# Deferring the wait for the block-result store to the following leg, with a semaphore that outlives the per-leg clear

A Trainium2 kernel in raw Bass, reviewed for correctness before it was run.

## The reference

~~~python
import math
import jax, jax.numpy as jnp
from jax import lax
import numpy as np
D_MODEL = 1024
BATCH = 1
SEQ = 512
DEPTH = 2
CHUNK = 64
RMS_EPS = 1e-6
SSM_GROUP = 16
SSM_WIDTH = D_MODEL // 4
SSM_GROUPS = SSM_WIDTH // SSM_GROUP
SSM_STATE = 64
GMLP_HEADS = 4
GMLP_HEAD_DIM = 64
GMLP_WIDTH = GMLP_HEADS * GMLP_HEAD_DIM
GMLP_BLOCK = 128
ATT_HEADS = 8
ATT_HEAD_DIM = 64
ATT_WIDTH = ATT_HEADS * ATT_HEAD_DIM
KV_RANK = 128
IDX_HEADS = 4
IDX_DIM = 64
TOPK_MAX = 256
Q_BLOCK = 128
MIX_WIDTH = SSM_WIDTH + GMLP_WIDTH + ATT_WIDTH
IN_SIZES = (SSM_WIDTH, GMLP_WIDTH, GMLP_WIDTH, ATT_WIDTH, KV_RANK, IDX_HEADS * IDX_DIM, IDX_DIM, IDX_HEADS)
IN_WIDTH = sum(IN_SIZES)
IN_SPLITS = [sum(IN_SIZES[:i + 1]) for i in range(len(IN_SIZES) - 1)]
PEER_HEADS = 8
PEER_KEY_DIM = 128
PEER_N_KEYS = 128
PEER_N_EXPERTS = PEER_N_KEYS * PEER_N_KEYS
PEER_TOPK = 16
PEER_TOKEN_BLOCK = 128
kernel_name = "hybrid_s5_gmlp_dsa_peer_adaln"
def rms_norm(x, g):
    xf = x.astype(jnp.float32)
    y = xf * lax.rsqrt(jnp.mean(xf * xf, axis=-1, keepdims=True) + RMS_EPS)
    return (y * g.astype(jnp.float32)).astype(x.dtype)
def ssm_mixer(u, a_re_log, a_im, b_re, b_im, c_re, c_im, d_skip, log_dt, w_glu, b_glu):
    f32 = jnp.float32
    Bsz, L, _ = u.shape
    uf = u.astype(f32)
    ug = uf.reshape(Bsz, L, SSM_GROUPS, SSM_GROUP)
    lam_re = -jnp.exp(a_re_log.astype(f32))
    lam_im = a_im.astype(f32)
    dt = jnp.exp(log_dt.astype(f32))[:, None]
    mag = jnp.exp(lam_re * dt)
    abar_re = mag * jnp.cos(lam_im * dt)
    abar_im = mag * jnp.sin(lam_im * dt)
    den = lam_re * lam_re + lam_im * lam_im
    p = abar_re - 1.0
    q = abar_im
    f_re = (p * lam_re + q * lam_im) / den
    f_im = (q * lam_re - p * lam_im) / den
    br = b_re.astype(f32)
    bi = b_im.astype(f32)
    bb_re = f_re[..., None] * br - f_im[..., None] * bi
    bb_im = f_re[..., None] * bi + f_im[..., None] * br
    bu_re = jnp.einsum('gph,blgh->blgp', bb_re, ug)
    bu_im = jnp.einsum('gph,blgh->blgp', bb_im, ug)
    a_re_t = jnp.broadcast_to(abar_re, bu_re.shape)
    a_im_t = jnp.broadcast_to(abar_im, bu_re.shape)
    def combine(left, right):
        a1r, a1i, b1r, b1i = left
        a2r, a2i, b2r, b2i = right
        return (a1r * a2r - a1i * a2i,
                a1r * a2i + a1i * a2r,
                a2r * b1r - a2i * b1i + b2r,
                a2r * b1i + a2i * b1r + b2i)
    _, _, s_re, s_im = lax.associative_scan(combine, (a_re_t, a_im_t, bu_re, bu_im), axis=1)
    y = (jnp.einsum('ghp,blgp->blgh', c_re.astype(f32), s_re)
         - jnp.einsum('ghp,blgp->blgh', c_im.astype(f32), s_im))
    y = y.reshape(Bsz, L, SSM_WIDTH) + d_skip.astype(f32) * uf
    yg = jax.nn.gelu(y)
    out = yg * jax.nn.sigmoid(yg @ w_glu.astype(f32) + b_glu.astype(f32))
    return out.astype(u.dtype)
def gmlp_mixer(u, v, w_sp, b_sp):
    Bsz, L, _ = u.shape
    nb = L // GMLP_BLOCK
    vf = v.reshape(Bsz, nb, GMLP_BLOCK, GMLP_HEADS, GMLP_HEAD_DIM).astype(jnp.float32)
    mu = jnp.mean(vf, axis=-1, keepdims=True)
    var = jnp.mean(jnp.square(vf - mu), axis=-1, keepdims=True)
    vn = ((vf - mu) * lax.rsqrt(var + RMS_EPS)).astype(v.dtype)
    chunk_id = jnp.arange(GMLP_BLOCK) // CHUNK
    mask = chunk_id[:, None] >= chunk_id[None, :]
    w = jnp.where(mask[None], w_sp, 0.0)
    mixed = jnp.einsum('hts,bnshd->bnthd', w, vn) + b_sp.T[None, None, :, :, None]
    out = u.reshape(Bsz, nb, GMLP_BLOCK, GMLP_HEADS, GMLP_HEAD_DIM) * mixed
    return out.reshape(Bsz, L, GMLP_WIDTH)
def dsa_mixer(q, c_kv, q_idx, k_idx, w_idx, w_uk, w_uv):
    f32 = jnp.float32
    Bsz, L = q.shape[0], q.shape[1]
    topk = min(TOPK_MAX, L // 4)
    nqb = L // Q_BLOCK
    slopes = jnp.exp2(-8.0 * (jnp.arange(ATT_HEADS, dtype=f32) + 1.0) / ATT_HEADS)
    q_abs = jnp.einsum('blhd,hdr->blhr', q, w_uk) * (ATT_HEAD_DIM ** -0.5)
    w_scaled = w_idx * (IDX_HEADS ** -0.5)
    key_chunk = jnp.arange(L) // CHUNK
    b_ix = jnp.arange(Bsz)[:, None, None]
    def to_blocks(a):
        return jnp.moveaxis(a.reshape((Bsz, nqb, Q_BLOCK) + a.shape[2:]), 1, 0)
    def block_fn(args):
        qa, qi, wi, qpos = args
        s = jnp.einsum('bthd,bsd->bths', qi, k_idx) * (IDX_DIM ** -0.5)
        score = jnp.einsum('bth,bths->bts', wi, jax.nn.relu(s)).astype(f32)
        adm = key_chunk[None, :] <= (qpos // CHUNK)[:, None]
        score = jnp.where(adm[None], score, -jnp.inf)
        sel_score, sel = lax.top_k(score, topk)
        valid = jnp.isfinite(sel_score)
        kv = c_kv[b_ix, sel]
        logits = jnp.einsum('bthr,btkr->bthk', qa, kv).astype(f32)
        dist = jnp.abs(qpos[None, :, None] - sel).astype(f32)
        logits = logits - slopes[None, None, :, None] * dist[:, :, None, :]
        logits = jnp.where(valid[:, :, None, :], logits, -jnp.inf)
        probs = jax.nn.softmax(logits, axis=-1).astype(kv.dtype)
        return jnp.einsum('bthk,btkr->bthr', probs, kv)
    qpos_blocks = jnp.arange(L).reshape(nqb, Q_BLOCK)
    o = lax.map(block_fn, (to_blocks(q_abs), to_blocks(q_idx), to_blocks(w_scaled), qpos_blocks))
    o = jnp.moveaxis(o, 0, 1).reshape(Bsz, L, ATT_HEADS, KV_RANK)
    out = jnp.einsum('blhr,hrd->blhd', o, w_uv)
    return out.reshape(Bsz, L, ATT_WIDTH)
def peer_ffn(h, w_q, sub_k1, sub_k2, peer_u, peer_v):
    f32 = jnp.float32
    Bsz, L, D = h.shape
    half = PEER_KEY_DIM // 2
    q = (h @ w_q).reshape(Bsz, L, PEER_HEADS, 2, half)
    s1 = jnp.einsum('blhd,nd->blhn', q[..., 0, :], sub_k1).astype(f32)
    s2 = jnp.einsum('blhd,nd->blhn', q[..., 1, :], sub_k2).astype(f32)
    v1, i1 = lax.top_k(s1, PEER_TOPK)
    v2, i2 = lax.top_k(s2, PEER_TOPK)
    ncand = PEER_TOPK * PEER_TOPK
    cand = (v1[..., :, None] + v2[..., None, :]).reshape(Bsz, L, PEER_HEADS, ncand)
    cand_idx = (i1[..., :, None] * PEER_N_KEYS + i2[..., None, :]).reshape(Bsz, L, PEER_HEADS, ncand)
    top_s, pos = lax.top_k(cand, PEER_TOPK)
    experts = jnp.take_along_axis(cand_idx, pos, axis=-1)
    gates = jax.nn.softmax(top_s, axis=-1).astype(h.dtype)
    n_tok = Bsz * L
    nb = n_tok // PEER_TOKEN_BLOCK
    hk = PEER_HEADS * PEER_TOPK
    hb = h.reshape(nb, PEER_TOKEN_BLOCK, D)
    eb = experts.reshape(nb, PEER_TOKEN_BLOCK, hk)
    gb = gates.reshape(nb, PEER_TOKEN_BLOCK, hk)
    def block_fn(args):
        hx, e, g = args
        act = jax.nn.gelu(jnp.einsum('tkd,td->tk', peer_u[e], hx))
        return jnp.einsum('tk,tkd->td', g * act, peer_v[e])
    out = lax.map(block_fn, (hb, eb, gb))
    return out.reshape(Bsz, L, D)
def setup_inputs(seed: int = 0) -> dict:
    key = jax.random.key(seed)
    ks = iter(jax.random.split(key, 40))
    D = D_MODEL
    NL = DEPTH
    def nrm(shape, scale):
        return jax.random.normal(next(ks), shape, jnp.float32) * scale
    x = nrm((BATCH, SEQ, D), 1.0)
    c = nrm((BATCH, D), 1.0)
    norm1_g = 1.0 + nrm((NL, D), 0.02)
    norm2_g = 1.0 + nrm((NL, D), 0.02)
    w_mod = nrm((NL, D, 6 * D), 0.5 * D ** -0.5)
    b_mod = nrm((NL, 6 * D), 0.02)
    w_in = nrm((NL, D, IN_WIDTH), D ** -0.5)
    ssm_a_re_log = math.log(0.5) + nrm((NL, SSM_GROUPS, SSM_STATE), 0.01)
    ssm_a_im = math.pi * jnp.arange(SSM_STATE, dtype=jnp.float32)[None, None, :] + nrm((NL, SSM_GROUPS, SSM_STATE), 0.01)
    ssm_b_re = nrm((NL, SSM_GROUPS, SSM_STATE, SSM_GROUP), (2 * SSM_GROUP) ** -0.5)
    ssm_b_im = nrm((NL, SSM_GROUPS, SSM_STATE, SSM_GROUP), (2 * SSM_GROUP) ** -0.5)
    ssm_c_re = nrm((NL, SSM_GROUPS, SSM_GROUP, SSM_STATE), 2.0 * SSM_STATE ** -0.5)
    ssm_c_im = nrm((NL, SSM_GROUPS, SSM_GROUP, SSM_STATE), 2.0 * SSM_STATE ** -0.5)
    ssm_d = nrm((NL, SSM_WIDTH), 0.5)
    ssm_log_dt = jax.random.uniform(next(ks), (NL, SSM_GROUPS), jnp.float32, math.log(1e-3), math.log(1e-1))
    ssm_w_glu = nrm((NL, SSM_WIDTH, SSM_WIDTH), SSM_WIDTH ** -0.5)
    ssm_b_glu = nrm((NL, SSM_WIDTH), 0.02)
    gmlp_w_sp = nrm((NL, GMLP_HEADS, GMLP_BLOCK, GMLP_BLOCK), 0.05)
    gmlp_b_sp = 1.0 + nrm((NL, GMLP_HEADS, GMLP_BLOCK), 0.02)
    kv_norm_g = 1.0 + nrm((NL, KV_RANK), 0.02)
    w_uk = nrm((NL, ATT_HEADS, ATT_HEAD_DIM, KV_RANK), KV_RANK ** -0.5)
    w_uv = nrm((NL, ATT_HEADS, KV_RANK, ATT_HEAD_DIM), KV_RANK ** -0.5)
    w_out = nrm((NL, MIX_WIDTH, D), MIX_WIDTH ** -0.5)
    peer_w_q = nrm((NL, D, PEER_HEADS * PEER_KEY_DIM), D ** -0.5)
    peer_k1 = nrm((NL, PEER_N_KEYS, PEER_KEY_DIM // 2), (PEER_KEY_DIM // 2) ** -0.5)
    peer_k2 = nrm((NL, PEER_N_KEYS, PEER_KEY_DIM // 2), (PEER_KEY_DIM // 2) ** -0.5)
    peer_u = nrm((NL, PEER_N_EXPERTS, D), D ** -0.5)
    peer_v = nrm((NL, PEER_N_EXPERTS, D), 0.3)
    final_g = 1.0 + nrm((D,), 0.02)
    return {"x": x, "c": c, "norm1_g": norm1_g, "norm2_g": norm2_g, "w_mod": w_mod, "b_mod": b_mod,
            "w_in": w_in, "ssm_a_re_log": ssm_a_re_log, "ssm_a_im": ssm_a_im, "ssm_b_re": ssm_b_re,
            "ssm_b_im": ssm_b_im, "ssm_c_re": ssm_c_re, "ssm_c_im": ssm_c_im, "ssm_d": ssm_d,
            "ssm_log_dt": ssm_log_dt, "ssm_w_glu": ssm_w_glu, "ssm_b_glu": ssm_b_glu,
            "gmlp_w_sp": gmlp_w_sp, "gmlp_b_sp": gmlp_b_sp, "kv_norm_g": kv_norm_g, "w_uk": w_uk,
            "w_uv": w_uv, "w_out": w_out, "peer_w_q": peer_w_q, "peer_k1": peer_k1, "peer_k2": peer_k2,
            "peer_u": peer_u, "peer_v": peer_v, "final_g": final_g}
def reference(x, c, norm1_g, norm2_g, w_mod, b_mod, w_in, ssm_a_re_log, ssm_a_im, ssm_b_re, ssm_b_im,
              ssm_c_re, ssm_c_im, ssm_d, ssm_log_dt, ssm_w_glu, ssm_b_glu, gmlp_w_sp, gmlp_b_sp,
              kv_norm_g, w_uk, w_uv, w_out, peer_w_q, peer_k1, peer_k2, peer_u, peer_v, final_g):
    Bsz, L, _ = x.shape
    c_act = jax.nn.silu(c)
    for l in range(DEPTH):
        mod = c_act @ w_mod[l] + b_mod[l]
        sh1, sc1, g1, sh2, sc2, g2 = jnp.split(mod[:, None, :], 6, axis=-1)
        h = rms_norm(x, norm1_g[l]) * (1.0 + sc1) + sh1
        proj = h @ w_in[l]
        u_a, u_b, v_b, q, ckv, qi, ki, wi = jnp.split(proj, IN_SPLITS, axis=-1)
        y_a = ssm_mixer(u_a, ssm_a_re_log[l], ssm_a_im[l], ssm_b_re[l], ssm_b_im[l], ssm_c_re[l],
                        ssm_c_im[l], ssm_d[l], ssm_log_dt[l], ssm_w_glu[l], ssm_b_glu[l])
        y_b = gmlp_mixer(u_b, v_b, gmlp_w_sp[l], gmlp_b_sp[l])
        y_c = dsa_mixer(q.reshape(Bsz, L, ATT_HEADS, ATT_HEAD_DIM), rms_norm(ckv, kv_norm_g[l]),
                        qi.reshape(Bsz, L, IDX_HEADS, IDX_DIM), ki, wi, w_uk[l], w_uv[l])
        mix = jnp.concatenate([y_a, y_b, y_c], axis=-1)
        x = x + g1 * (mix @ w_out[l])
        h = rms_norm(x, norm2_g[l]) * (1.0 + sc2) + sh2
        x = x + g2 * peer_ffn(h, peer_w_q[l], peer_k1[l], peer_k2[l], peer_u[l], peer_v[l])
    return rms_norm(x, final_g)
_drawn_inputs = setup_inputs
def setup_inputs(seed=0):
    import zlib
    import numpy as np
    out = dict(_drawn_inputs(seed))
    spreads = {}
    factors = {'norm2_g': 4.541,
     'ssm_a_re_log': 64.0,
     'ssm_a_im': 3.188,
     'ssm_b_re': 3.951,
     'ssm_b_im': 4.426,
     'ssm_c_re': 11.869,
     'ssm_c_im': 10.66,
     'ssm_log_dt': 3.597,
     'ssm_w_glu': 5.136,
     'ssm_b_glu': 24.69,
     'gmlp_b_sp': 7.116,
     'kv_norm_g': 7.329,
     'final_g': 19.527}
    for name, (base, spread) in spreads.items():
        noise = np.random.default_rng([zlib.crc32(name.encode()), seed]).standard_normal(out[name].shape)
        drawn = base * np.exp(spread * noise) if base else spread * noise
        out[name] = __import__('jax').numpy.asarray(drawn.astype(out[name].dtype))
    for name, factor in factors.items():
        out[name] = (out[name] * factor).astype(out[name].dtype)
    return out
~~~

## The kernel before

This version passed the check below.

Parts that the change does not touch are left out, as marked.

~~~python
import math
from contextlib import ExitStack
import concourse.bass as bass
from concourse import mybir
F32 = mybir.dt.float32
I32 = mybir.dt.int32
U32 = mybir.dt.uint32
ALU = mybir.AluOpType
ACT = mybir.ActivationFunctionType
AXX = mybir.AxisListType.X
D = 1024
T = 128
SEQ = 512
NB = SEQ // T
DEPTH = 2
KT = D // 128
EPS = 1e-6
IN_W = 1732
AH, AHD, RANK = 8, 64, 128
IH = 4
TOPK = 128
PH, PK, NKEY = 8, 16, 128
HK = PH * PK
NEXP = NKEY * NKEY
NR = 8
GB = 2
NBAT = HK // GB
AHEAD = NR // GB
LEAD = 2
ND = 4
MOD_EARLY = 9
NEG = -1e30
GONE = -3e38
GELU_A, GELU_S = 0.044715, math.sqrt(2.0 / math.pi)
C_V, C_Q, C_CKV, C_QI, C_KI, C_WI = 512, 768, 1280, 1408, 1664, 1728
GROUPS = [(0, 512), (512, 512), (1024, 512), (1536, IN_W - 1536)]
SHIFT1, SCALE1, GATE1, SHIFT2, SCALE2, GATE2 = range(6)
PACE = {
    "start": [4], "projected": [8, 10, 12, 14], "states": [16], "gated": [18],
    "picked": [20 + (r + 1) * 3 // 4 for r in range(16)],
    "heads": [32 + (h + 1) * 3 // 2 for h in range(8)],
    "values": [45], "x1": [47], "h2": [49], "queries": [51, 52],
    "routing": [54, 55, 57, 58, 60, 62],
}
PACE_FIRST = dict(
    PACE, mod=[3, 4, 5, 6, 7, 8, 9, 10, 10, 22, 25, 28], prepared=[3, 5, 6, 7, 8, 9, 9, 10, 10, 10], start=[10],
    projected=[10, 11, 13, 14])
def is_first(b):
    return isinstance(b, int) and b == 0
def upto(b, stage, i=0):
    return (PACE_FIRST if is_first(b) else PACE)[stage][i]
NAMES = """x_in ss1 h_ready hT_ps hT_sb proj_ps proj_sb ki_cached bu_ps bu_used prods y_ps glu_in glu_th
yg_ready z_ps z_th vn_ready ckvn_ready g_ps mix_ready ckvT_ps ckv_cached sc_ps relu_sb qa_ps qa_sb
lg_ps lg_used nmax exp_done p_ready pt_ps pt_sb o_ps o_sb yc_ps yc_sb out_ps x1_ready ss2 h2_ready
h2T_ps h2T_sb pq_ps pq_sb s_ps top_ready gexp routed chain act_pre act_th w_ready diag_ready dots
mixed xn_ready x_stored x1_loaded x1_saved cc_exp crep_ready e_ready e_ps mod_ps mod_sb gained b_loaded params scored gain2_in c_loaded w_l0 w_l1
gain_in state_re""".split()
def build(nc, A, out):
    ctx = ExitStack()
    with ctx:
        def sb(name, cols, dt=F32, rows=128):
            return ctx.enter_context(nc.sbuf_tensor(name, [rows, cols], dt))
        def ps(name, cols):
            return ctx.enter_context(nc.psum_tensor(name, [128, cols], F32))
        ringU = [sb(f"ringU{i}", D) for i in range(NR)]
        ringV = [sb(f"ringV{i}", D) for i in range(NR)]
        wring = [sb(f"wring{i}", KT * 512) for i in range(2)]
        modb = sb("modb", 6 * D)
        wk = sb("wk", 4 * D)
        xs, hh, hT = sb("xs", D), sb("hh", D), sb("hT", D)
        mixT = sb("mixT", D)
        pr = sb("pr", 3 * 512 + 260)
        h2g, g2g = sb("h2g", D), sb("g2g", D)
        cosT, sinT = sb("cosT", D), sb("sinT", D)
        BBre, BBim = sb("BBre", 256), sb("BBim", 256)
        CCre, nCre, nCim = sb("CCre", 256), sb("nCre", 256), sb("nCim", 256)
        wglu, wuk, wuv, wsT = sb("wglu", 512), sb("wuk", 512), sb("wuv", 512), sb("wsT", 512)
        kT, kvg, bsp = sb("kT", 128), sb("kvg", 128), sb("bsp", 512, rows=1)
        ckv_all, ckvT_all, kiT_all = sb("ckv_all", 512), sb("ckvT_all", 512), sb("kiT_all", 512)
        nd0 = sb("nd0", 512)
        ident = sb("ident", 128)
        diag = sb("diag", ND * 128)
        ones = sb("ones", 128, rows=1)
# ... lines 84 to 87 left out
        m8 = sb("m8", 8)
        sm = pr[:, 0:40 * 8]
        iota16 = sb("iota16", 16)
        cols = sb("cols", 64)
        it = sb("it", 16, I32)
        state = sb("state", 16)
        abat, atmp = sb("abat", 2 * GB), sb("atmp", 2 * GB)
        wbat = sb("wbat", 2 * GB)
        py = ps("py", D)
        pj = [ps("pj0", 512), ps("pj1", 512)]
        pw = ps("pw", 4 * 512)
        x_mid = nc.dram_tensor("x_mid", [SEQ, D], F32, kind="Internal").ap()
        x_mix = nc.dram_tensor("x_mix", [SEQ, D], F32, kind="Internal").ap()
        ux = A["peer_u"].rearrange("l e d -> (l e) d")
        vx = A["peer_v"].rearrange("l e d -> (l e) d")
        def col(i, n=1):
            return cols[:, i:i + n]
        SS1, RS1, SS2, RS2, B128, LIMP, PCOL, HALF, ODD = range(9)
        V5, R5, MU, DEN, NM, RD, WSC, DSK, BGH, CACT, EVEN = 9, 14, 19, 23, 31, 39, 47, 51, 53, 55, 63
        S = {n: ctx.enter_context(nc.semaphore(n)) for n in NAMES}
        nums = sorted(s.num for s in S.values())
        assert nums == list(range(nums[0], nums[0] + len(nums)))
        arrive = ctx.enter_context(nc.semaphore("arrive"))
        go = {e: ctx.enter_context(nc.semaphore("go_" + e)) for e in ("pool", "act", "pe", "dve")}
        landU = [ctx.enter_context(nc.semaphore(f"landU{i}")) for i in range(NR)]
        landV = [ctx.enter_context(nc.semaphore(f"landV{i}")) for i in range(NR)]
        consts = ctx.enter_context(nc.semaphore("consts"))
        LAND = 16 * HK // NR
        NPAR = 33
        def meet(eng, name):
            eng.drain().then_inc(arrive, 1)
            eng.wait_ge(go[name], 1)
            eng.sem_inc(go[name], -1)
        def legs(eng, leg):
            leg(0, 0, True, None, 0)
            with eng.Fori(1, NB) as b:
                leg(0, b, True, (0, b - 1), (b - 1) * LAND)
            leg(1, 0, True, (0, NB - 1), (NB - 1) * LAND)
            with eng.Fori(1, NB) as b:
                leg(1, b, True, (1, b - 1), (b + (NB - 1)) * LAND)
            leg(1, 0, False, (1, NB - 1), (2 * NB - 1) * LAND)
        def parameter_loads(eng, l):
            npar = [0]
            def par(dst, src):
                eng.dma_start(dst, src, allow_slow_non_contiguous=True).then_inc(S["params"], 16)
                npar[0] += 1
            for gg in range(2):
                lo = 64 * gg
                for j in range(2):
                    for i, name in ((0, "ssm_a_re_log"), (1, "ssm_a_im")):
                        par(sm[lo:lo + 64, i * 8:(i + 1) * 8].rearrange("p (q j) -> p j q", q=4)[:, j],
                            A[name][l].rearrange("(j q g) n -> j g n q", q=4, g=2)[j, gg])
                    par(sm[lo:lo + 64, 16:24].rearrange("p (q j) -> p j q", q=4)[:, j],
                        A["ssm_log_dt"][l].rearrange("(j q g) -> j g q", q=4, g=2)[j, gg].partition_broadcast(64))
                for at, name in ((0, "ssm_b_re"), (128, "ssm_b_im")):
# ... lines 143 to 159 left out
            assert npar[0] == NPAR, npar
        block = ctx.enter_context(nc.Block())
        @block.gpsimd
        def _(pool):
# ... lines 164 to 174 left out
            def leg(l, b, mixers, g, before):
                def rows(ring, land, src, j, freed, idx):
                    for k in range(j * GB, (j + 1) * GB):
                        if freed is not None:
                            pool.wait_ge(freed, k - NR + 1)
                        pool.indirect_dma_start(
                            out=ring[k % NR][:, :], out_offset=None, in_=src,
                            in_offset=bass.IndirectOffsetOnAxis(ap=idx[:, k % HK:k % HK + 1], axis=0),
                        ).then_inc(land[k % NR], 16)
                if g is not None:
                    for j in range(AHEAD, AHEAD + LEAD):
                        rows(ringU, landU, ux, j, S["dots"], idx_g)
                    for j in range(AHEAD, NBAT):
                        if j + LEAD < NBAT:
                            rows(ringU, landU, ux, j + LEAD, S["dots"], idx_g)
                        rows(ringV, landV, vx, j, S["mixed"], idx_g)
                if mixers:
                    pool.wait_ge(S["routed"], 1)
                    if g is not None:
                        pool.wait_ge(S["dots"], HK)
                        pool.wait_ge(S["mixed"], HK)
                pool.drain().then_inc(arrive, 1)
                if mixers:
# ... lines 198 to 201 left out
                pool.wait_ge(go["pool"], 1)
                pool.sem_inc(go["pool"], -1)
            legs(pool, leg)
        @block.scalar
        def _(a):
            a.wait_ge(consts, 16)
            def leg(l, b, mixers, g, before):
                done = [0]
                def gathered(n):
                    if g is None:
                        return
                    while done[0] < n:
                        j = done[0]
                        if j < NBAT:
                            a.wait_ge(S["act_pre"], j + 1)
                            a.activation(atmp[:, (j % 2) * GB:(j % 2 + 1) * GB], atmp[:, (j % 2) * GB:(j % 2 + 1) * GB],
                                         ACT.Tanh, scale=GELU_S).then_inc(S["act_th"], 1)
                        if j >= 1:
                            a.wait_ge(S["w_ready"], j)
                            for k in range((j - 1) * GB, j * GB):
                                if k >= ND:
                                    a.wait_ge(S["mixed"], k - ND + 1)
                                a.activation(diag[:, (k % ND) * 128:(k % ND + 1) * 128], ident[:, :], ACT.Copy,
                                             scale=wbat[:, k % (2 * GB):k % (2 * GB) + 1]).then_inc(S["diag_ready"], 1)
                        done[0] += 1
                def copy(dst, src, sem):
                    a.activation(dst, src, ACT.Copy).then_inc(S[sem], 1)
                def modulation(n0, n1):
                    for n in range(n0, n1):
                        a.wait_ge(S["mod_ps"], n + 1)
                        copy(modb[:, n * 512:(n + 1) * 512], pj[n % 2][:, :], "mod_sb")
                        gathered(upto(b, "mod", n))
                if mixers:
                    if is_first(b):
                        a.wait_ge(S["c_loaded"], 16)
                        a.activation(cols[:, EVEN - 8:EVEN], sm[:, 312:320], ACT.Exp, scale=-1.0).then_inc(S["cc_exp"], 1)
                    if is_first(b):
                        parameter_loads(a, l)
                        modulation(0, MOD_EARLY)
                        a.wait_ge(S["gained"], 1)
                    a.wait_ge(S["x_in"], 16)
                    a.activation(hh[:, :], xs[:, :], ACT.Square, accum_out=col(SS1)).then_inc(S["ss1"], 1)
                    gathered(upto(b, "start"))
                    for n in range(2):
                        a.wait_ge(S["hT_ps"], n + 1)
                        copy(hT[:, n * 512:(n + 1) * 512], pj[n][:, :], "hT_sb")
                    for n in range(4):
                        a.wait_ge(S["proj_ps"], n + 1)
                        wide = 512 if n < 3 else 260
                        copy(pr[:, n * 512:n * 512 + wide], pj[n % 2][:, 0:wide], "proj_sb")
                        if n < 3:
                            gathered(upto(b, "projected", n))
                    copy(kiT_all[:, bass.ds(b * T, T)], pj[1][:, 128:256], "ki_cached")
                    gathered(upto(b, "states"))
                    a.wait_ge(S["ckvT_ps"], 1)
                    copy(ckvT_all[:, bass.ds(b * T, T)], pj[1][:, 256:384], "ckv_cached")
                    copy(ckv_all[:, bass.ds(b * T, T)], wk[:, 1664:1792], "ckv_cached")
                    a.wait_ge(S["glu_in"], 1)
                    a.activation(wk[:, 256:512], wk[:, 256:512], ACT.Tanh, scale=GELU_S).then_inc(S["glu_th"], 1)
                    gathered(upto(b, "gated"))
                    a.wait_ge(S["z_ps"], 1)
                    for j in range(2):
                        a.activation(wk[:, 512 + j * 128:640 + j * 128], pj[0][:, 256 + j * 128:384 + j * 128], ACT.Tanh,
                                     scale=0.5, bias=col(BGH + j)).then_inc(S["z_th"], 1)
                    for h in range(IH):
# ... lines 267 to 269 left out
                    for n in range(2):
                        a.wait_ge(S["qa_ps"], n + 1)
                        a.activation(hh[:, n * 512:(n + 1) * 512], pj[n][:, :], ACT.Copy,
                                     scale=AHD ** -0.5).then_inc(S["qa_sb"], 1)
                    if is_first(b):
                        modulation(MOD_EARLY, 12)
                    gathered(upto(b, "picked", 15))
# ... lines 277 to 319 left out
        def _(t):
            t.wait_ge(consts, 9)
            def leg(l, b, mixers, g, before):
                done = [0]
                def gathered(n):
                    if g is None:
                        return
                    while done[0] < n:
                        j = done[0]
                        if j >= 1:
                            for k in range((j - 1) * GB, j * GB):
                                t.wait_ge(S["diag_ready"], k + 1)
                                t.wait_ge(landV[k % NR], before + 16 * (k // NR + 1))
                                for c in range(2):
                                    mm = t.matmul(py[:, c * 512:(c + 1) * 512], diag[:, (k % ND) * 128:(k % ND + 1) * 128],
                                                  ringV[k % NR][:, c * 512:(c + 1) * 512], start=k == 0, stop=k == HK - 1)
                                mm.then_inc(S["mixed"], 1)
                        done[0] += 1
                def turn(dst, src, last=None):
                    m = t.transpose(dst, src, ident[:, :])
                    if last:
                        m.then_inc(S[last], 1)
                wn = [0]
                def weights():
                    n = wn[0]
                    wn[0] += 1
                    if is_first(b):
                        t.wait_ge(S[f"w_l{n % 2}"], 16 * (n // 2 + 1))
                    elif n >= 2:
                        t.wait_ge(S[f"w_l{n % 2}"], 16 * (n // 2))
                    return wring[n % 2]
                def modulation(n0, n1, crep):
                    for n in range(n0, n1):
                        wt = weights()
                        if n >= 2:
                            t.wait_ge(S["mod_sb"], n - 1)
                        for k in range(KT):
                            t.matmul(pj[n % 2][:, :], crep[:, k * 128:(k + 1) * 128], wt[:, k * 512:(k + 1) * 512],
                                     start=k == 0, stop=False)
                        t.matmul(pj[n % 2][:, :], ones[0:1, :], modb[0:1, n * 512:(n + 1) * 512],
                                 start=False, stop=True).then_inc(S["mod_ps"], 1)
                        gathered(upto(b, "mod", n) - 1)
                if mixers:
                    if is_first(b):
                        t.wait_ge(S["crep_ready"], 1)
                        t.wait_ge(S["b_loaded"], 16)
                        modulation(0, MOD_EARLY - 1, mixT)
                        t.wait_ge(S["e_ready"], 1)
                        for i in range(2):
                            turn(pw[:, i * 128:(i + 1) * 128], wk[:, 512 + i * 128:640 + i * 128])
# ... lines 370 to 372 left out
                        for h in range(4):
                            turn(pw[:, 1024 + h * 128:1152 + h * 128], wk[:, 2048 + h * 128:2176 + h * 128])
                        turn(pw[:, 1536:1664], wk[:, 1792:1920], "e_ps")
                        modulation(MOD_EARLY - 1, MOD_EARLY, mixT)
                        t.wait_ge(S["mod_sb"], MOD_EARLY)
                    gathered(3)
                    t.wait_ge(S["h_ready"], 1)
                    for k in range(KT):
                        turn(pj[k // 4][:, (k % 4) * 128:(k % 4 + 1) * 128], hh[:, k * 128:(k + 1) * 128],
                             "hT_ps" if k % 4 == 3 else None)
                    t.wait_ge(S["hT_sb"], 2)
                    def across(dst, wt, gc, c0, width, last=None):
                        for k in range(KT):
                            mm = t.matmul(dst, wt[:, k * gc + c0:k * gc + c0 + width], hT[:, k * 128:(k + 1) * 128],
                                          start=k == 0, stop=k == KT - 1)
                        return mm
                    def along(dst, wt, gc, c0, width):
                        for k in range(KT):
                            mm = t.matmul(dst, hT[:, k * 128:(k + 1) * 128], wt[:, k * gc + c0:k * gc + c0 + width],
                                          start=k == 0, stop=k == KT - 1)
                        return mm
# ... lines 394 to 428 left out
                    for j in range(2):
                        for q in range(4):
                            m = q * 2 + j
                            dst = pj[0][32 * q:32 * q + 32, j * 128:(j + 1) * 128]
                            cs = slice(j * 128 + 32 * q, j * 128 + 32 * q + 32)
                            for i, (C, at) in enumerate(((CCre, 0), (nCre, 2048), (nCim, 1024), (nCim, 3072))):
                                mm = t.matmul(dst, C[:, cs], wk[:, at + m * 128:at + (m + 1) * 128], start=i == 0, stop=i == 3)
                    mm.then_inc(S["y_ps"], 1)
                    gathered(upto(b, "states") - 1)
                    t.wait_ge(S["vn_ready"], 1)
                    t.wait_ge(S["ki_cached"], 1)
                    for h in range(4):
                        dst = pj[1][64 * (h % 2):64 * (h % 2) + 64, (h // 2) * 128:(h // 2 + 1) * 128]
                        t.matmul(dst, wk[:, 1024 + h * 64:1088 + h * 64], wsT[:, h * 128:(h + 1) * 128], start=True, stop=False)
                        mm = t.matmul(dst, ones[0:1, 0:64], bsp[0:1, h * 128:(h + 1) * 128], start=False, stop=True)
                    mm.then_inc(S["g_ps"], 1)
                    t.wait_ge(S["ckvn_ready"], 1)
# ... lines 446 to 456 left out
                    for h in range(IH):
                        lo = 64 * (h % 2)
                        at = 1408 if h < 2 else 1536
                        t.matmul(pw[:, h * 512:(h + 1) * 512], pr[lo:lo + 64, at:at + 128], kiT_all[lo:lo + 64, :],
                                 start=True, stop=True).then_inc(S["sc_ps"], 1)
                    t.wait_ge(S["z_th"], 2)
                    t.wait_ge(S["ckv_cached"], 2)
                    for n in range(2):
                        for i in range(4):
                            at = 768 + i * 128 if i < 2 else 1024 + (i - 2) * 128
                            mm = t.matmul(pj[n][:, i * 128:(i + 1) * 128], wuk[64 * n:64 * n + 64, i * 128:(i + 1) * 128],
                                          pr[64 * n:64 * n + 64, at:at + 128], start=True, stop=True)
                        mm.then_inc(S["qa_ps"], 1)
                    if is_first(b):
                        t.wait_ge(S["qa_sb"], 2)
                        t.wait_ge(S["crep_ready"], 2)
                        modulation(MOD_EARLY, 12, hT)
                        t.wait_ge(S["mod_sb"], 12)
                    gathered(upto(b, "picked", 15) - 1)
                    t.wait_ge(S["relu_sb"], 4)
# ... lines 477 to 483 left out
                    def values(h):
# ... lines 485 to 487 left out
                        for s in range(4):
                            turn(pj[h % 2][:, s * 128:(s + 1) * 128], wk[:, 3072 + (h % 2) * 512 + s * 128:3200 + (h % 2) * 512 + s * 128],
                                 "pt_ps" if s == 3 else None)
                        t.wait_ge(S["pt_sb"], h + 1)
                        if h == 4:
# ... lines 493 to 518 left out
                    for k in range(KT):
                        turn(pj[k // 4][:, (k % 4) * 128:(k % 4 + 1) * 128], hh[:, k * 128:(k + 1) * 128],
                             "h2T_ps" if k % 4 == 3 else None)
                    gathered(upto(b, "h2") - 1)
                    t.wait_ge(S["h2T_sb"], 2)
# ... lines 524 to 540 left out
        def _(v):
# ... lines 542 to 552 left out
            def leg(l, b, mixers, g, before):
# ... lines 554 to 568 left out
                def gathered(n):
                    if g is None:
                        return
                    while done[0] < n:
# ... lines 573 to 589 left out
                        done[0] += 1
                def rsqrt(dst, src, bits):
                    tmp = bits.bitcast(F32)
                    link(v.tensor_scalar(bits, src.bitcast(I32), 1, None, ALU.logical_shift_right))
                    link(v.tensor_scalar(dst.bitcast(I32), bits, -1.0, float(0x5f3759df), ALU.mult, ALU.add))
                    for _ in range(3):
                        link(v.tensor_tensor(tmp, dst, dst, ALU.mult))
                        link(v.tensor_tensor(tmp, tmp, src, ALU.mult))
                        link(v.tensor_scalar(tmp, tmp, -0.5, 1.5, ALU.mult, ALU.add))
                        link(v.tensor_tensor(dst, dst, tmp, ALU.mult))
                def sm8(i):
                    return sm[:, i * 8:(i + 1) * 8]
                def exp8(dst, x, lo, hi):
                    n, r, p, q = sm8(24), sm8(25), sm8(26), sm8(27)
                    link(v.tensor_scalar(r, x, lo, hi, ALU.max, ALU.min))
# ... lines 605 to 615 left out
                    link(v.tensor_scalar(q.bitcast(I32), q.bitcast(I32), 23, None, ALU.logical_shift_left))
                    link(v.tensor_tensor(dst, p, q, ALU.mult))
                def parameters():
                    v.wait_ge(S["cc_exp"], 1)
                    e = cols[:, EVEN - 8:EVEN]
                    link(v.tensor_scalar(e, e, 1.0, None, ALU.add))
                    link(v.reciprocal(e, e))
                    link(v.tensor_tensor(e, e, sm[:, 312:320], ALU.mult))
                    v.tensor_copy(mixT[:, :].rearrange("p (k m) -> p k m", k=KT),
                                  spread_c()).then_inc(S["crep_ready"], 1)
                    gathered(upto(b, "prepared", 0))
                    gathered(upto(b, "prepared", 1))
                    v.wait_ge(S["params"], 16 * NPAR)
                    are, aim, ldt = sm8(0), sm8(1), sm8(2)
                    dt, lre, mag = sm8(3), sm8(4), sm8(5)
# ... lines 631 to 735 left out
                    settled()
                    v.tensor_copy(m8[:, :], mag).then_inc(S["e_ready"], 1)
                    gathered(upto(b, "prepared", 9))
                    v.wait_ge(S["mod_sb"], 6)
                    v.wait_ge(S["e_ps"], 1)
                    note(v.tensor_copy(BBre[:, :], pw[:, 0:256]))
                    note(v.tensor_copy(BBim[:, :], pw[:, 256:512]))
# ... lines 743 to 753 left out
                    link(v.tensor_tensor(col(LIMP), col(LIMP), col(PCOL), ALU.subtract))
                    gained(SCALE1, hh[:, :], 1)
                def spread_c():
                    return cols[:, EVEN - 8:EVEN].unsqueeze(2).broadcast_to([128, KT, 128])
                def gained(i, gain, count):
                    v.scalar_tensor_tensor(mod(i), mod(i), 1.0, gain, ALU.add, ALU.mult).then_inc(S["gained"], 1)
                    v.wait_ge(S["gained"], count)
                def mod(i, c0=0, n=D):
                    return modb[:, i * D + c0:i * D + c0 + n]
# ... lines 763 to 767 left out
                def mixer():
                    if is_first(b):
                        parameters()
                    else:
                        link(v.tensor_scalar(col(B128), col(B128), 128.0, None, ALU.add))
                        link(v.tensor_scalar(col(LIMP), col(LIMP), 128.0, None, ALU.add))
# ... lines 774 to 846 left out
                    v.tensor_scalar(mixT[:, 0:256], yt, 0.5, None, ALU.mult).then_inc(S["mix_ready"], 1)
                    if is_first(b):
                        v.wait_ge(S["proj_ps"], 4)
                        v.tensor_copy(hT[:, :].rearrange("p (k m) -> p k m", k=KT), spread_c()).then_inc(S["crep_ready"], 1)
                    v.wait_ge(S["ckv_cached"], 2)
                    sc, am, nd, D_ = wk[:, 0:512], wk[:, 1024:1536], wk[:, 1536:2048], wk[:, 512:1024]
# ... lines 853 to 859 left out
                    for h in range(1, IH):
                        v.wait_ge(S["relu_sb"], h + 1)
                        link(v.scalar_tensor_tensor(sc, wk[:, 2048 + h * 512:2560 + h * 512], col(WSC + h), sc, ALU.mult, ALU.add))
                    v.tensor_tensor(sc, sc, am, ALU.add).then_inc(S["scored"], 1)
                    v.wait_ge(S["scored"], 1)
                    link(v.tensor_tensor(nd, am, nd, ALU.add))
                    gathered(upto(b, "gated") + 1)
# ... lines 867 to 871 left out
                    link(v.tensor_tensor(D_, D_, nd, ALU.add))
                    if is_first(b):
                        v.wait_ge(S["mod_sb"], 10)
                        v.wait_ge(S["gain2_in"], 16)
                        gained(SCALE2, wk[:, 3 * D:4 * D], 2)
                    def scale_p(h):
                        v.wait_ge(S["exp_done"], h + 1)
                        link(v.reciprocal(col(RD + h), col(DEN + h)))
                        P = wk[:, 3072 + (h % 2) * 512:3584 + (h % 2) * 512]
                        v.tensor_scalar(P, P, col(RD + h), None, ALU.mult).then_inc(S["p_ready"], 1)
                    for h in range(AH):
# ... lines 883 to 885 left out
                        L = wk[:, 2048 + (h % 2) * 512:2560 + (h % 2) * 512]
# ... lines 887 to 965 left out
                    eq4 = wk[:, 0:2048].rearrange("p (h j a) -> p h j a", h=8, j=16)
                    for src, half, dst in ((af, 0, e1), (bf, 1, e2)):
                        link(v.tensor_tensor(eq, src.unsqueeze(2).broadcast_to([128, 128, 16]),
                                             iota16[:, :].unsqueeze(1).broadcast_to([128, 128, 16]), ALU.is_equal))
                        keys = ixf[:, half * 128:(half + 1) * 128].rearrange("p (h a) -> p h a", h=8)
                        link(v.tensor_tensor(eq4, eq4, keys.unsqueeze(2).broadcast_to([128, 8, 16, 16]), ALU.mult))
                        link(v.tensor_reduce(dst, eq, AXX, ALU.add))
                        gathered(upto(b, "routing", 5))
                    link(v.tensor_scalar(e1, e1, float(NKEY), float(l * NEXP), ALU.mult, ALU.add))
# ... lines 975 to 984 left out
                gathered(NBAT + 1)
                if g is not None:
                    v.wait_ge(S["mixed"], HK)
                    v.wait_ge(S["x1_loaded"], 16)
                    link(v.tensor_tensor(wk[:, 0:D], py[:, :], g2g[:, :], ALU.mult))
                    if g[0] < DEPTH - 1:
                        v.tensor_tensor(wk[:, D:2 * D], wk[:, 0:D], wk[:, 3 * D:4 * D], ALU.add).then_inc(S["xn_ready"], 1)
                    else:
                        link(v.tensor_tensor(wk[:, D:2 * D], wk[:, 0:D], wk[:, 3 * D:4 * D], ALU.add))
                        xn = wk[:, D:2 * D]
                        link(v.tensor_tensor_reduce(out=wk[:, 0:D], in0=xn, in1=xn, scale=1.0, scalar=0.0,
                                                    op0=ALU.mult, op1=ALU.add, accum_out=col(SS1)))
                        link(v.tensor_scalar(col(SS1), col(SS1), 1.0 / D, EPS, ALU.mult, ALU.add))
                        rsqrt(col(RS1), col(SS1), it[:, 2:3])
                        v.wait_ge(S["gain_in"], 16)
                        v.scalar_tensor_tensor(wk[:, D:2 * D], xn, col(RS1), wk[:, 2 * D:3 * D], ALU.mult,
                                               ALU.mult).then_inc(S["xn_ready"], 1)
                if mixers:
                    note(v.tensor_copy(h2g[:, :], hh[:, :]))
                    note(v.tensor_copy(g2g[:, :], mod(GATE2)))
                    note(v.tensor_copy(gate_g[:, :], gate_w[:, :]))
                    note(v.tensor_copy(idx_g[:, :], idx_w[:, :]))
                meet(v, "dve")
            legs(v, leg)
        @block.sync
        def _(sp):
            sp.wait_ge(consts, 16)
            def bcast(row, n=128):
                return row.partition_broadcast(n)
            def leg(l, b, mixers, g, before):
                wn = [0 if is_first(b) else 2]
                users = [("proj_ps", i + 1) for i in range(4)]
                if is_first(b):
                    users = ([("mod_ps", i + 1) for i in range(MOD_EARLY)] + users
                             + [("mod_ps", i + 1) for i in range(MOD_EARLY, 12)])
                users += [("out_ps", 1), ("out_ps", 2), ("pq_ps", 1), ("pq_ps", 2)]
                def weights(src, c0, width):
                    n = wn[0]
                    wn[0] += 1
                    if n >= 2:
                        sem, count = users[n - 2]
                        sp.wait_ge(S[sem], count)
                    sp.dma_start(wring[n % 2][:, 0:KT * width].rearrange("p (k c) -> p k c", k=KT),
                                 src.rearrange("(k p) c -> p k c", p=128)[:, :, c0:c0 + width]).then_inc(S[f"w_l{n % 2}"], 16)
                if mixers:
                    if is_first(b):
                        sp.dma_start(sm[:, 312:320], A["c"].rearrange("o (k p) -> p (o k)", p=128),
                                     allow_slow_non_contiguous=True).then_inc(S["c_loaded"], 16)
                        sp.dma_start(modb[0:1, :], A["b_mod"][l].rearrange("(o n) -> o n", o=1)).then_inc(S["b_loaded"], 16)
                    src = A["x"].rearrange("o s d -> (o s) d") if l == 0 else x_mid
                    sp.dma_start(xs[:, :], src[bass.ds(b * T, T), :]).then_inc(S["x_in"], 16)
                    if is_first(b):
                        for n in range(MOD_EARLY):
                            weights(A["w_mod"][l], n * 512, 512)
                    for c0, width in GROUPS if is_first(b) else GROUPS[2:]:
                        weights(A["w_in"][l], c0, width)
                    if is_first(b):
                        for n in range(MOD_EARLY, 12):
                            weights(A["w_mod"][l], n * 512, 512)
                        sp.wait_ge(S["scored"], 1)
                        sp.dma_start(wk[:, 3 * D:4 * D], bcast(A["norm2_g"][l])).then_inc(S["gain2_in"], 16)
                    for name in ("w_out", "peer_w_q"):
                        for n in range(2):
                            weights(A[name][l], n * 512, 512)
                    sp.wait_ge(S["x1_ready"], 2)
                    sp.dma_start(x_mix[bass.ds(b * T, T), :], xs[:, :]).then_inc(S["x1_saved"], 16)
                    for c0, width in GROUPS[:2]:
                        weights(A["w_in"][l], c0, width)
                if g is not None:
                    gl, gb = g
                    if mixers:
                        sp.wait_ge(S["routed"], 1)
                    sp.dma_start(wk[:, 3 * D:4 * D], x_mix[bass.ds(gb * T, T), :]).then_inc(S["x1_loaded"], 16)
                    if gl == DEPTH - 1:
                        sp.dma_start(wk[:, 2 * D:3 * D], bcast(A["final_g"])).then_inc(S["gain_in"], 16)
                    sp.wait_ge(S["xn_ready"], 1)
                    dst = (out.rearrange("o s d -> (o s) d") if gl == DEPTH - 1 else x_mid)[bass.ds(gb * T, T), :]
                    sp.dma_start(dst, wk[:, D:2 * D]).then_inc(S["x_stored"], 16)
                    sp.wait_ge(S["x_stored"], 16)
                if mixers:
                    sp.wait_ge(S["x1_saved"], 16)
                    for i in range(2):
                        sp.wait_ge(S[f"w_l{i}"], 16 * ((wn[0] - (0 if is_first(b) else 2)) // 2))
                sp.wait_ge(arrive, 4)
                sp.sem_inc(arrive, -4)
                sp.sem_clear(range(nums[0], nums[-1] + 1))
                for s in go.values():
                    sp.sem_inc(s, 1)
            legs(sp, leg)
_INS = ["x", "c", "norm1_g", "norm2_g", "w_mod", "b_mod", "w_in", "ssm_a_re_log", "ssm_a_im", "ssm_b_re",
        "ssm_b_im", "ssm_c_re", "ssm_c_im", "ssm_d", "ssm_log_dt", "ssm_w_glu", "ssm_b_glu", "gmlp_w_sp",
        "gmlp_b_sp", "kv_norm_g", "w_uk", "w_uv", "w_out", "peer_w_q", "peer_k1", "peer_k2", "peer_u",
        "peer_v", "final_g"]
def kernel(**inputs):
    import numpy as np
    import concourse.bacc as bacc
    from concourse.bass_utils import run_bass_kernel_spmd
    nc = bacc.Bacc("TRN2", target_bir_lowering=False, num_devices=1)
    arrays, A = {}, {}
    for name in _INS:
        a = np.ascontiguousarray(inputs[name])
        arrays[f"in_{name}"] = a
        A[name] = nc.dram_tensor(f"in_{name}", a.shape, mybir.dt.from_np(a.dtype), kind="ExternalInput").ap()
    out = nc.dram_tensor("out", (1, SEQ, D), F32, kind="ExternalOutput").ap()
    build(nc, A, out)
    r = run_bass_kernel_spmd(nc, [arrays], core_ids=[0])
    return r.results[0]["out"]
~~~

## The change

The sync engine should no longer stall at the end of each leg until the block's result has landed in DRAM. `x_stored` leaves the set of semaphores that is cleared every leg. The store's completion is collected by `stored()` in the next leg, just before the `x_in` load, so the store overlaps the meeting of the engines and the start of the next leg. The first leg, which has no store, adds a credit of 16, and one last `stored()` after all legs covers the final block.

~~~diff
--- before.py
+++ after.py
@@ -52,9 +52,9 @@
 NAMES = """x_in ss1 h_ready hT_ps hT_sb proj_ps proj_sb ki_cached bu_ps bu_used prods y_ps glu_in glu_th
 yg_ready z_ps z_th vn_ready ckvn_ready g_ps mix_ready ckvT_ps ckv_cached sc_ps relu_sb qa_ps qa_sb
 lg_ps lg_used nmax exp_done p_ready pt_ps pt_sb o_ps o_sb yc_ps yc_sb out_ps x1_ready ss2 h2_ready
 h2T_ps h2T_sb pq_ps pq_sb s_ps top_ready gexp routed chain act_pre act_th w_ready diag_ready dots
-mixed xn_ready x_stored x1_loaded x1_saved cc_exp crep_ready e_ready e_ps mod_ps mod_sb gained b_loaded params scored gain2_in c_loaded w_l0 w_l1
+mixed xn_ready x1_loaded x1_saved cc_exp crep_ready e_ready e_ps mod_ps mod_sb gained b_loaded params scored gain2_in c_loaded w_l0 w_l1
 gain_in state_re""".split()
 def build(nc, A, out):
     ctx = ExitStack()
     with ctx:
@@ -111,8 +111,9 @@
         go = {e: ctx.enter_context(nc.semaphore("go_" + e)) for e in ("pool", "act", "pe", "dve")}
         landU = [ctx.enter_context(nc.semaphore(f"landU{i}")) for i in range(NR)]
         landV = [ctx.enter_context(nc.semaphore(f"landV{i}")) for i in range(NR)]
         consts = ctx.enter_context(nc.semaphore("consts"))
+        x_stored = ctx.enter_context(nc.semaphore("x_stored"))
         LAND = 16 * HK // NR
         NPAR = 33
         def meet(eng, name):
             eng.drain().then_inc(arrive, 1)
@@ -235,8 +236,10 @@
                     if is_first(b):
                         a.wait_ge(S["c_loaded"], 16)
                         a.activation(cols[:, EVEN - 8:EVEN], sm[:, 312:320], ACT.Exp, scale=-1.0).then_inc(S["cc_exp"], 1)
                     if is_first(b):
+                        if l > 0:
+                            a.wait_ge(S["x_in"], 16)
                         parameter_loads(a, l)
                         modulation(0, MOD_EARLY)
                         a.wait_ge(S["gained"], 1)
                     a.wait_ge(S["x_in"], 16)
@@ -1010,8 +1013,11 @@
         def _(sp):
             sp.wait_ge(consts, 16)
             def bcast(row, n=128):
                 return row.partition_broadcast(n)
+            def stored():
+                sp.wait_ge(x_stored, 16)
+                sp.sem_inc(x_stored, -16)
             def leg(l, b, mixers, g, before):
                 wn = [0 if is_first(b) else 2]
                 users = [("proj_ps", i + 1) for i in range(4)]
                 if is_first(b):
@@ -1030,8 +1036,10 @@
                     if is_first(b):
                         sp.dma_start(sm[:, 312:320], A["c"].rearrange("o (k p) -> p (o k)", p=128),
                                      allow_slow_non_contiguous=True).then_inc(S["c_loaded"], 16)
                         sp.dma_start(modb[0:1, :], A["b_mod"][l].rearrange("(o n) -> o n", o=1)).then_inc(S["b_loaded"], 16)
+                    if not (l == 0 and is_first(b)):
+                        stored()
                     src = A["x"].rearrange("o s d -> (o s) d") if l == 0 else x_mid
                     sp.dma_start(xs[:, :], src[bass.ds(b * T, T), :]).then_inc(S["x_in"], 16)
                     if is_first(b):
                         for n in range(MOD_EARLY):
@@ -1058,10 +1066,11 @@
                     if gl == DEPTH - 1:
                         sp.dma_start(wk[:, 2 * D:3 * D], bcast(A["final_g"])).then_inc(S["gain_in"], 16)
                     sp.wait_ge(S["xn_ready"], 1)
                     dst = (out.rearrange("o s d -> (o s) d") if gl == DEPTH - 1 else x_mid)[bass.ds(gb * T, T), :]
-                    sp.dma_start(dst, wk[:, D:2 * D]).then_inc(S["x_stored"], 16)
-                    sp.wait_ge(S["x_stored"], 16)
+                    sp.dma_start(dst, wk[:, D:2 * D]).then_inc(x_stored, 16)
+                else:
+                    sp.sem_inc(x_stored, 16)
                 if mixers:
                     sp.wait_ge(S["x1_saved"], 16)
                     for i in range(2):
                         sp.wait_ge(S[f"w_l{i}"], 16 * ((wn[0] - (0 if is_first(b) else 2)) // 2))
@@ -1070,8 +1079,9 @@
                 sp.sem_clear(range(nums[0], nums[-1] + 1))
                 for s in go.values():
                     sp.sem_inc(s, 1)
             legs(sp, leg)
+            stored()
 _INS = ["x", "c", "norm1_g", "norm2_g", "w_mod", "b_mod", "w_in", "ssm_a_re_log", "ssm_a_im", "ssm_b_re",
         "ssm_b_im", "ssm_c_re", "ssm_c_im", "ssm_d", "ssm_log_dt", "ssm_w_glu", "ssm_b_glu", "gmlp_w_sp",
         "gmlp_b_sp", "kv_norm_g", "w_uk", "w_uv", "w_out", "peer_w_q", "peer_k1", "peer_k2", "peer_u",
         "peer_v", "final_g"]
~~~

## The check

The check is the build for the chip, then a run in the instruction-level simulator with its race detector on. The run must end, and the outputs must be finite and agree with the reference within bounds. The ways it can end:

A. it passes
B. a data race: two accesses to the same memory (SBUF, PSUM or DRAM) that nothing orders, a PSUM bank conflict among them
C. a semaphore race: a wait that different increments can meet, or an increment or clear that is not ordered with a wait and can change what the wait sees
D. deadlock or hang: instructions wait on each other for ever, whether the build finds the cycle, the simulator stops, or the run times out
E. NaN or inf turns up in an output or on the way
F. wrong values: finite, but they differ from the reference by more than the check allows
G. a read of memory that was never written or still holds another tile's data, or an access out of bounds
H. the build refuses the kernel: no space, an operand or instruction that the hardware rules do not allow, or a check of the builder such as low-precision accumulation
I. the chip stops the program with an error

## The review, before the run

The riskiest point is the lifetime of `wk[:, D:2 * D]`. It is the source of the result store `sp.dma_start(dst, wk[:, D:2 * D]).then_inc(x_stored, 16)`. Before the change, the sync engine waited for completion ahead of `sp.wait_ge(arrive, 4)`, so no engine entered the next leg while the read was open. Now only `stored()` closes it.

**Legs with mixers.** `stored()` precedes the `x_in` load on the sync engine.
- ACT waits for `x_in` before its Square, and DVE and PE appear to follow through `ss1` and `h_ready`. Some of the lines between are not shown.
- In leg (1, 0) the parameter loads could reach `wk` early. The new `if l > 0: a.wait_ge(S["x_in"], 16)` holds them. DVE does not touch `wk` before its `params` wait.
- The gather work cannot use `wk` as scratch, because it already ran interleaved with mixers that fill `wk`.

These legs look ordered.

**The last leg, `leg(1, 0, False, (1, NB - 1), ...)`.** `stored()` sits under `if mixers:`, so it does not run here. The store issued by leg (1, 3) is still uncollected when this leg begins. The sync engine issues the `x1_loaded` and `gain_in` loads, then waits only for `xn_ready`.

DVE finishes the gathers, waits for `mixed` and `x1_loaded`, and writes `wk[:, D:2 * D]`. The first write is `link(v.tensor_tensor(wk[:, D:2 * D], wk[:, 0:D], ...))`. No wait on `x_stored` lies between the earlier store's read and this write. The meeting proves that the store was issued, not that it completed. This is an unordered write after read on the same SBUF bytes.

**Semaphore count.**

| Legs | Adds | Takes | Value after |
|---|---|---|---|
| (0,0) | 16 by `sem_inc` | none | 16 |
| (0,1..3) | 16 each | 16 each | 16 |
| (1,0) | 16 | 16 | 16 |
| (1,1..3) | 16 each | 16 each | 16 |
| last, no mixers | 16 | none | 32 |
| closing `stored()` | none | 16 | 16 |

There are nine additions and eight takes. At the end two stores share the semaphore, and `sp.wait_ge(x_stored, 16)` can be met by the older one. The Trainium skill's DMA page warns of two DMAs in flight sharing one semaphore. The last block's output is therefore not covered by the final wait. This is a second fault, but it comes later than the DVE write, because the last store is issued only after `xn_ready`.

**Could queue order save the buffer?** The same skill page says that, within one queue of one engine, a later descriptor's completion implies that earlier ones have finished reading. `x1_loaded` is issued on the sync queue behind the old store. A detector that modelled this would excuse the write and leave only the semaphore fault. A detector that accepts only semaphore edges reports the write. In real time the store probably ends long before the write, so values should stay right.

**Checked and found safe.**
- Removing one entry from `NAMES` keeps the numbers contiguous, and `x_stored` lies outside `sem_clear`.
- `x_mid`: rows are stored in one leg, collected in the next, and read by a later or the same leg after `stored()`.
- `x_mix`: still guarded by `x1_saved`.
- `out`: the two outstanding stores write different rows.
- Deadlock: every take has a credit, and the credit in leg (0, 0) feeds leg (0, 1).
- The early `x_in` wait on ACT depends only on the sync engine and the previous store.
- Shapes, dtypes and arithmetic are unchanged.

The place that deserves least trust is the last leg's DVE write to `wk[:, D:2 * D]`, because `stored()` is skipped when `mixers` is false.

Chances: A 0.11, B 0.61, C 0.22, D 0.01, E 0.005, F 0.02, G 0.01, H 0.01, I 0.005.

Forecast: B.

## The result

The version failed with a semaphore race.

~~~text
SemaphoreRace: The program ends on core 0 but no engine of the core is ordered after these semaphore increments. Wait for each on core 0 before the program ends (a plain Pool drain also waits for Pool's own DMAs):
  semaphore $198 x_stored: SP (I-17838) (incremented it to 32)
~~~

## The repair

A later version passed the same check. Against the failing version:

~~~diff
--- before.py
+++ after.py
@@ -1026,25 +1026,25 @@
                 users += [("out_ps", 1), ("out_ps", 2), ("pq_ps", 1), ("pq_ps", 2)]
                 def weights(src, c0, width):
                     n = wn[0]
                     wn[0] += 1
                     if n >= 2:
                         sem, count = users[n - 2]
                         sp.wait_ge(S[sem], count)
                     sp.dma_start(wring[n % 2][:, 0:KT * width].rearrange("p (k c) -> p k c", k=KT),
                                  src.rearrange("(k p) c -> p k c", p=128)[:, :, c0:c0 + width]).then_inc(S[f"w_l{n % 2}"], 16)
+                if g is not None:
+                    stored()
                 if mixers:
                     if is_first(b):
                         sp.dma_start(sm[:, 312:320], A["c"].rearrange("o (k p) -> p (o k)", p=128),
                                      allow_slow_non_contiguous=True).then_inc(S["c_loaded"], 16)
                         sp.dma_start(modb[0:1, :], A["b_mod"][l].rearrange("(o n) -> o n", o=1)).then_inc(S["b_loaded"], 16)
-                    if not (l == 0 and is_first(b)):
-                        stored()
                     src = A["x"].rearrange("o s d -> (o s) d") if l == 0 else x_mid
                     sp.dma_start(xs[:, :], src[bass.ds(b * T, T), :]).then_inc(S["x_in"], 16)
                     if is_first(b):
                         for n in range(MOD_EARLY):
                             weights(A["w_mod"][l], n * 512, 512)
                     for c0, width in GROUPS if is_first(b) else GROUPS[2:]:
                         weights(A["w_in"][l], c0, width)
                     if is_first(b):
                         for n in range(MOD_EARLY, 12):
~~~

## Which parts matter

Each of these was run through the same check:

- only the part of the repair at lines 1035 to 1035 (from `if mixers:`) of the failing version: deadlocked ("DeadlockException: Deadlock detected! / simulate(): machine quiescent with 27 timeline(s) still parked — deadlock: /   core 0 I-11660: parked on SemWait { wait: SyncWait { sync_type: semaphore, id: 152, ant_name: Some("act_th"), wait_mode: sem_ge_imm, wait_value: Some(1), wait_reg: None }, receive_overhead_ns: 7 }")
- only the part of the repair at lines 1040 to 1041 (from `if not (l == 0 and is_first(b)):`) of the failing version: failed with a semaphore race, as before

## Why

**The fault.** `x_stored` works as a credit counter that must be taken once for every add. Every leg adds 16. With a gathered block, the add is the store, `sp.dma_start(dst, wk[:, D:2 * D]).then_inc(x_stored, 16)`. Without one, it is `sp.sem_inc(x_stored, 16)`.

The takes follow a different condition. In the failing version `stored()` stands under `if mixers:`, inside `if not (l == 0 and is_first(b)):`. The last leg, `leg(1, 0, False, (1, NB - 1), ...)`, has a gathered block but no mixers, so it adds without taking.

**The count.** There are nine legs.
- (0,0) adds 16 and takes nothing, leaving 16.
- (0,1) to (0,3) and (1,0) to (1,3) are seven legs. Each takes 16 and adds 16, leaving 16.
- The last leg adds 16 on top of the uncollected 16, reaching 32.
- The closing `stored()` does `sp.wait_ge(x_stored, 16)` and takes 16, leaving 16.

That is nine adds against eight takes. By this count only the last leg's store can bring the value to 32, which is the increment the tool names: "incremented it to 32". The closing wait asks for 16, and the store issued in leg (1,3) already supplies that. Nothing is therefore ordered after the last store, which writes rows 384 to 511 of `out`.

**The repair.** It moves the take. `if g is not None:` / `stored()` now stands ahead of `if mixers:`, and the two lines under `if mixers:` go. Eight legs have `g`, so there are eight takes plus the closing one: nine against nine. The value is 0 when each store is issued. The closing wait can only be met by the last store's full 16. This is a cure, since the wait now covers the output.

**The parts.** Both halves are needed.
- With only the addition, legs with both `g` and mixers take twice. In leg (0,1), SP runs the new `stored()` first and brings the count to 0. SP then reaches the old `stored()`, which waits for 16. The `x_in` load and the next store, which would add 16, come later on SP itself. On ACT, `a.wait_ge(S["x_in"], 16)` precedes `gathered`, the only place in the printed code that raises `act_th`. So SP waits on its own later store, ACT waits on SP, and the printed waiter on `act_th` waits on ACT. The run deadlocked.
- With only the removal, no leg takes at all. One closing wait for 16 faces 144, and the run failed with a semaphore race.

The repair also moves the take ahead of the `c_loaded` and `b_loaded` loads. The count does not need that, and no run shown has the repaired condition with the take after those loads. The edit to `NAMES` is what lets the count carry over from leg to leg, because `sem_clear` no longer resets it. ACT's extra wait on `x_in` has no part in this count.

**Not settled.** In the last leg DVE writes `wk[:, D:2 * D]` while the previous store from the same bytes is uncollected. The printed result reports no memory race there. It does not show whether the checker counted the write as ordered through the SP queue and `x1_loaded`, or for another reason. In the repaired version `stored()` precedes the `x1_loaded` load, and DVE waits for that load before the write, so the semaphore order is explicit.

## On a chip

The code lets the program pass its closing wait on the earlier store's count, so the last 128 rows of `out` may not have landed when it ends. The Trainium skill's page "DMA: Bandwidth & Descriptors" says that two DMAs in flight on one semaphore can satisfy a wait before the data has landed. Nothing shown says whether the runtime waits for outstanding DMAs at program end, so actual damage is not established.

## The review in hindsight

The review named the cause. Its table reaches 32, it counts "nine additions and eight takes", and it says "The last block's output is therefore not covered by the final wait." It then chose B, ranking this as "a second fault, but it comes later than the DVE write".

The step that went wrong is the claim that the DVE write is "an unordered write after read on the same SBUF bytes". It assumed that only a wait on `x_stored` could order the two, and left its own counter-argument open under "Could queue order save the buffer?"

For the chip, that question could have been worked out, though the pages do not say what the checker models. The old store and the `x1_loaded` load are both issued by SP, in that order, and both move 128 rows of `D` elements. By the DMA page's rule for the number of engines, both use all 16. The same page says a later descriptor's completion implies that earlier ones in its queue have finished reading. DVE waits for `x1_loaded` at 16 before it writes, so by that page the reads are over. No such argument exists for the closing wait, because SP issues no DMA after the last store whose completion is waited for, and the older store's 16 already meets the wait. The suspicion without an escape was C.

## What to carry to other kernels

When a semaphore is taken out of a per-iteration clear and used as a credit, count adds and takes over every form of the loop body, including the odd first and last calls. Where a take collects the previous iteration's add, its condition must hold in each iteration that follows an add and not in the first, which has nothing to collect. A leftover credit makes the final "at least" wait pass on an older DMA, so check that the counter is 0 when each one is issued, the last included. When moving a take, add and remove in one edit: here one half alone deadlocked and the other half alone still raced.
